# A change to a kernel

A Trainium2 kernel in raw Bass. Each change is traced through the code before it is run; then its result is given, and at the end why.

## The inputs

From the reference program:

~~~python
D_MODEL = 2048
BATCH = 1
SEQ = 256
DEPTH = 2
N_EVEN = (DEPTH + 1) // 2
N_ODD = DEPTH // 2
N_MEM = 256
RMS_EPS = 1e-6
D_FF = 4 * D_MODEL
DN_HEADS = 8
DN_HEAD_DIM = 128
DN_WIDTH = DN_HEADS * DN_HEAD_DIM
DN_CONV = 3
DN_CHUNK = 64
SC_WIDTH = D_MODEL - DN_WIDTH
SC_CONV = 3
EV_IN = 4 * DN_WIDTH + 4 * DN_HEADS + 3 * SC_WIDTH
EV_OUT = DN_WIDTH + SC_WIDTH
DSA_PATTERNS = ((128, 1), (512, 4), (2048, 16))
DSA_GROUPS = len(DSA_PATTERNS)
DSA_HEADS_PER_GROUP = 4
DSA_HEAD_DIM = 128
DSA_HEADS = DSA_GROUPS * DSA_HEADS_PER_GROUP
DSA_QKV = DSA_HEADS * DSA_HEAD_DIM
DSA_OUT = DSA_HEADS_PER_GROUP * DSA_HEAD_DIM
REL_BUCKETS = 32
REL_MAX_DIST = 1024
NEG_INF = -1e30
RW_HEADS = 8
RW_HEAD_DIM = 64
RW_WIDTH = RW_HEADS * RW_HEAD_DIM
RW_DECAY_LORA = 64
RW_AAA_LORA = 64
RW_GATE_LORA = 128
RW_SPLITS = (RW_WIDTH, RW_WIDTH, RW_WIDTH, RW_DECAY_LORA, RW_DECAY_LORA, RW_AAA_LORA, RW_AAA_LORA, RW_GATE_LORA)
RW_IN = sum(RW_SPLITS)
RW_GN_EPS = 64e-5
XA_HEADS = 4
~~~

The reference program's inputs, by name, type and shape:

~~~text
x: float32 [1, 256, 2048]
mem: float32 [1, 256, 2048]
rel_bias: float32 [32, 12]
norm_mix: float32 [2, 2048]
norm_xattn: float32 [2, 2048]
norm_mem: float32 [2, 2048]
norm_ffn: float32 [2, 2048]
xa_wq: float32 [2, 2048, 512]
xa_wk: float32 [2, 2048, 512]
xa_wv: float32 [2, 2048, 512]
xa_wo: float32 [2, 512, 2048]
xa_qn: float32 [2, 128]
xa_kn: float32 [2, 128]
ffn_w1: float32 [2, 2048, 8192]
ffn_w2: float32 [2, 8192, 2048]
ev_w_in: float32 [1, 2048, 7200]
ev_w_out: float32 [1, 2048, 2048]
dn_conv: float32 [1, 3072, 3]
dn_a_log: float32 [1, 2, 8]
dn_dt_bias: float32 [1, 2, 8]
dn_norm: float32 [1, 128]
sc_conv: float32 [1, 1024, 3]
od_w_in: float32 [1, 2048, 6528]
od_w_out: float32 [1, 1024, 2048]
ca_qn: float32 [1, 128]
ca_kn: float32 [1, 128]
rw_mu: float32 [1, 1920]
rw_w0: float32 [1, 2, 512]
rw_w2: float32 [1, 2, 64, 512]
rw_a0: float32 [1, 2, 512]
rw_a2: float32 [1, 2, 64, 512]
rw_g2: float32 [1, 128, 512]
rw_k_k: float32 [1, 512]
rw_k_a: float32 [1, 512]
rw_r_k: float32 [1, 8, 64]
rw_ln_w: float32 [1, 512]
rw_ln_b: float32 [1, 512]
~~~

## The kernel

This version passes the check below. Parts that the changes do not touch are left out, as marked.

~~~python
from contextlib import ExitStack
import concourse.bass as bass
from concourse import mybir
P = 128
D = 2048
S = 256
NT = S // P
KD = D // P
RAW = 4
SPLIT = 4
AHEAD = SPLIT
UNIT = 1024
# ... lines 13 to 21 left out
MULT, ADD, SUB, MAX = ALU.mult, ALU.add, ALU.subtract, ALU.max
# ... lines 23 to 26 left out
DSA_H = DSA_G * DSA_HG
# ... lines 28 to 35 left out
RW_F = RW_W // P
KAPPA = 0.6065306597126334
GN_EPS = 64e-5
XA_H = 4
HEAD_SCALE = float(P) ** -0.5
LEVELS = 7
FF_TURNS = 4
FF_CHUNKS = 8
FF_UNITS = 64
# ... lines 45 to 55 stand in the diff
    at, chunk, unit = {}, 0, 0
    for name, chunks, _ in GEMMS:
        at[name] = (chunk, unit)
        chunk += chunks
        unit += sum(UNITS_OF[name]) + EARLY.get(name, 0)
# ... lines 61 to 82 left out
        self.engine, self.sem, self.n = engine, sem, 0
# ... lines 84 to 87 left out
def build(nc, x_in, mem_in, stream, small, wide, masks, bias_table, rel_bias, bias_line, bias_rows, x_out):
# ... lines 89 to 93 left out
    with ctx:
# ... lines 95 to 109 left out
        mwork = place("mwork", [P, 4 * XA_H * S], offset=mem_at)
        mem_kT = [place(f"mem_kT{l}", [P, XA_H, S]) for l in range(2)]
        mem_v = [place(f"mem_v{l}", [P, NT, XA_H * P]) for l in range(2)]
# ... lines 113 to 117 left out
        split_hi = place("split_hi", [P, SPLIT, UNIT], F32R)
        split_lo = place("split_lo", [P, SPLIT, UNIT], F32R)
# ... lines 120 to 123 left out
        rwork = place("rwork", [P, 2 * SPLIT * UNIT], offset=hT_at - 8 * SPLIT * UNIT)
# ... lines 125 to 128 left out
        oT_hi = place("oT_hi", [P, XA_H, S], F32R, offset=work_at + 4 * 14336)
        oT_lo = place("oT_lo", [P, XA_H, S], F32R, offset=work_at + 4 * 15360)
# ... lines 131 to 133 left out
        bank = [ctx.enter_context(nc.psum_tensor(f"bank{i}", [P, 512], F32)) for i in range(8)]
# ... lines 135 to 162 left out
        s_hi, s_lo = sem("s_hi"), sem("s_lo")
        s_used = sem("s_used")
# ... lines 165 to 202 left out
        s_early, s_early_x = sem("s_early"), sem("s_early_x")
# ... lines 204 to 207 left out
        s_tables, s_rw, s_rtanh, s_rwm, s_rlw0, s_lw, s_rgm, s_rgs, s_ram, s_ra, s_rvt, s_rv = (
            sem(n) for n in ("s_tables", "s_rw", "s_rtanh", "s_rwm", "s_rlw0", "s_lw", "s_rgm", "s_rgs", "s_ram", "s_ra", "s_rvt", "s_rv"))
# ... lines 210 to 240 left out
        def f32(ap):
            return ap.bitcast(F32)
        def pe_keep_busy(out, n):
            for _ in range(n):
                nc.tensor.matmul(out[:, 0:256], lhsT=ident, rhs=const[:, 0:256], start=True, stop=True)
# ... lines 246 to 251 stand in the diff
                act.wait_ge(s_raw[b % RAW], turn * (FF_UNITS // 2 // RAW * 16) + (b // RAW + 1) * 16)
# ... lines 253 to 266 stand in the diff
                    write_hi(act, next_hi[0])
                next_hi[0] += 1
        def lo_upto(dve, n):
            while next_lo[0] < min(n, n_units):
                if next_lo[0] not in early_units:
                    write_lo(dve, next_lo[0])
                next_lo[0] += 1
        class Gemm:
            def __init__(self, pe, name, turn=0, turns=(FF_CHUNKS, FF_UNITS)):
                self.pe, self.turn, self.turns = pe, turn, turns
                self.chunk0, self.unit0 = starts[name]
                self.name = name
            def unit(self, n):
                u = self.unit0 + n
                self.pe.wait_ge(s_lo, self.turn * self.turns[1] + (u + 1))
                return split_hi[:, u % SPLIT], split_lo[:, u % SPLIT]
# ... lines 283 to 287 left out
            def row_chunk(self, c, lhsT, k_tiles=KD, k_ready=None, after_unit=None):
                acc = self.banks(c)
                for k in range(k_tiles):
                    if k_ready:
                        k_ready(k)
                    if k % 2 == 0:
                        w_hi, w_lo = self.unit(units_before(self.name, c) + k // 2)
                    cols = slice((k % 2) * 512, (k % 2 + 1) * 512)
                    for t in range(NT):
                        x_hi, x_lo = lhsT(k, t)
                        out = acc[t][:, :]
                        nc.tensor.matmul(out, lhsT=x_hi, rhs=w_hi[:, cols], start=k == 0, stop=False)
# ... lines 300 to 306 stand in the diff
                g = self.chunk0 + c
                self.banks(c)
                for i in range(4):
                    out = wide_bank(g, i)
                    for j in range(2):
                        w_hi, w_lo = self.unit(units_before(self.name, c) + 2 * i + j)
# ... lines 313 to 321 left out
                        m.then_inc(s_used, 1)
            def column_chunk(self, c, tiles=4, k_ready=None, after_unit=None):
                acc = self.banks(c)
                for i in range(tiles):
                    for j in range(2):
                        n = units_before(self.name, c) + 2 * i + j
# ... lines 328 to 341 left out
                        m.then_inc(s_used, used)
# ... lines 343 to 346 left out
        def chunk_done(name, c):
            return starts[name][1] + units_before(name, c + 1)
# ... lines 349 to 352 left out
        def _(sp):
# ... lines 354 to 365 left out
            with sp.Fori(1, n_units // 2 // RAW) as turn:
                for slot in range(RAW):
                    sp.wait_ge(s_lo, turn * (2 * RAW) + 2 * (slot - RAW + 1))
# ... lines 369 to 374 left out
        def pe_norm(pe, name):
            n, e = NORM_NO[name], SCALED.index(name) + 1
# ... lines 377 to 390 left out
        def act_norm(act, name, hT_free, between=None):
# ... lines 392 to 397 left out
            act.wait_ge(s_used, hT_free)
# ... lines 399 to 482 left out
        mk, mk_sq = W(16384, NT, XA_H * P), W(17408, NT, XA_H * P)
# ... lines 484 to 498 left out
        def pe_memory_keys(pe, l):
            pe.wait_ge(s_mk, l + 1)
            for h in range(XA_H):
# ... lines 502 to 506 left out
        def take_row_chunk(act, name, c, dst, scale=None):
            banks, taken = chunk_banks(name, c)
            hi_upto(act, chunk_done(name, c) + AHEAD)
            act.wait_ge(s_used, chunk_done(name, c))
            for t in range(NT):
                nc.scalar.activation(dst(t), banks[t][:, :], ACT.Copy, scale=scale(t) if scale else 1.0).then_inc(taken, 1)
# ... lines 513 to 519 left out
        def act_memory_keys(act, l):
            for b in range(2):
                act.wait_ge(s_mk_tr, 2 * l + b + 1)
                nc.scalar.activation(mem_kT[l][:, 2 * b:2 * b + 2, :], aux[2 + b][:, :].rearrange("p (h s) -> p h s", s=S),
                                     ACT.Copy).then_inc(s_mkT, 1)
        def dve_memory_squares(dve, l):
# ... lines 526 to 529 left out
            for t in range(NT):
                own = slice(XA_H * t, XA_H * t + XA_H)
                m = nc.vector.tensor_scalar(mk_ms[:, own], mk_ss[:, own], 1.0 / P, mm_em[:, t:t + 1], MULT, ADD)
# ... lines 533 to 541 left out
        xq_sq, xqT = W(8192, XA_H, S), W(9216, XA_H, S)
        xp = W(10240, NT, XA_H, S)
        xpT = W(12288, NT, XA_H, S)
        def pe_out_cross(pe, l, out_name, k_tiles, tile_of, k_ready, after_unit, early=0):
# ... lines 546 to 552 stand in the diff
            pe_turn(pe, f"xattn{l}", range(3), x)
            pe.wait_ge(s_mm, 4)
            pe_turn(pe, f"xattn{l}", range(3, 4), x)
            def in_keys(u):
# ... lines 557 to 559 left out
                elif u == 3:
                    taken_of(pe, out_name, 3)
                    pe_turn(pe, f"xattn{l}", range(6, 8), x)
            Gemm(pe, f"mem_k{l}").row_chunk(0, mT_tile, k_ready=hT_ready(pe, f"mem{l}"), after_unit=in_keys)
# ... lines 564 to 567 left out
            def in_values(u):
                if u == 1:
                    pe_cross_squares(pe, l)
                elif u == 3:
                    pe_cross_scores(pe, l)
            Gemm(pe, f"mem_v{l}").row_chunk(0, mT_tile, after_unit=in_values)
            pe_cross_mix(pe, l)
            for c in range(4):
                k_ready = None if c else lambda k: pe.wait_ge(s_xoT, 2 * l + 1 + k // 2)
                Gemm(pe, f"xa_o{l}").row_chunk(c, oT_tile, k_tiles=XA_H, k_ready=k_ready)
# ... lines 578 to 580 left out
        def pe_cross_squares(pe, l):
            pe.wait_ge(s_xq, l + 1)
            for t in range(NT):
                for h in range(XA_H):
                    m = nc.tensor.matmul(aux[0][:, t * XA_H + h:t * XA_H + h + 1],
# ... lines 586 to 598 left out
        def pe_cross_mix(pe, l):
# ... lines 600 to 612 left out
            for h in range(XA_H):
# ... lines 614 to 624 left out
        def act_out_cross(act, l, out_name):
# ... lines 626 to 637 left out
            act.wait_ge(s_used, chunk_done(out_name, 3))
# ... lines 639 to 653 left out
            act.wait_ge(s_used, chunk_done(f"xa_q{l}", 0))
# ... lines 655 to 677 left out
            act.wait_ge(s_used, chunk_done(f"mem_v{l}", 0))
            act.wait_ge(s_mm, 6)
            for t in range(NT):
                nc.scalar.activation(mem_v[l][:, t, :], banks[t][:, :], ACT.Copy, scale=mm_rs[:, t:t + 1]).then_inc(taken, 1)
# ... lines 682 to 690 left out
            for b in range(2):
                act.wait_ge(s_xo, 2 * l + b + 1)
                nc.scalar.activation(oT_hi[:, 2 * b:2 * b + 2, :], aux[b][:, :].rearrange("p (h s) -> p h s", s=S),
                                     ACT.Copy).then_inc(s_xoh, 1)
# ... lines 695 to 703 left out
        def dve_out_cross(dve, l, out_name):
            start = {n: starts[n][1] for n in (out_name, f"mem_k{l}", f"xa_q{l}", f"mem_v{l}")}
            for c in range(4):
# ... lines 707 to 713 left out
                if c in (1, 2):
                    if l == 0:
                        dve.wait_ge(s_mm, 1)
                        own = slice((c - 1) * P, c * P)
# ... lines 718 to 740 left out
            for t in range(NT):
                own = slice(XA_H * t, XA_H * t + XA_H)
# ... lines 743 to 770 left out
            for b in range(2):
                dve.wait_ge(s_xoh, 2 * l + b + 1)
                nc.vector.tensor_tensor(oT_lo[:, 2 * b:2 * b + 2, :], aux[b][:, :].rearrange("p (h s) -> p h s", s=S),
                                        f32(oT_hi[:, 2 * b:2 * b + 2, :]), SUB).then_inc(s_xoT, 1)
# ... lines 775 to 782 left out
        def dve_add_to_x(dve, name, c):
            banks, taken = chunk_banks(name, c)
            lo_upto(dve, chunk_done(name, c) + AHEAD)
            dve.wait_ge(s_used, chunk_done(name, c))
# ... lines 787 to 823 left out
        def act_ffn(act, l):
            name = f"ffn{l}"
            hi_upto(act, starts[name][1] + AHEAD)
            def one_turn(turn, last):
                for c in range(FF_CHUNKS):
# ... lines 829 to 840 left out
                    act.wait_ge(s_used, turn * FF_UNITS + chunk_done(name, c))
                    for i in range(4):
                        nc.scalar.activation(relu[:, c % 2, i * S:(i + 1) * S], wide_bank(g, i)[:, S:2 * S],
                                             ACT.Copy).then_inc(s_um, 1)
# ... lines 845 to 869 left out
        def dve_ffn(dve, l):
            name = f"ffn{l}"
            lo_upto(dve, starts[name][1] + AHEAD)
            def one_turn(turn, last):
                for c in range(FF_CHUNKS):
# ... lines 875 to 881 left out
                    if c < 4:
# ... lines 883 to 890 left out
                        nc.vector.tensor_tensor(u_lo[:, 4 * c:4 * c + 4, :].rearrange("p k s -> p (k s)"), usq[:, c],
                                                f32(u_hi[:, 4 * c:4 * c + 4, :].rearrange("p k s -> p (k s)")), SUB).then_inc(s_u, 1)
                        continue
                    banks, taken = chunk_banks(name, c)
                    dve.wait_ge(s_used, turn * FF_UNITS + chunk_done(name, c))
# ... lines 896 to 904 left out
        SMALL, MASKS, HALF = 5, LEVELS - 1, P // 2
        HALVES = [slice(0, HALF), slice(HALF, P)]
        SIDES = [(HALVES[0], HALVES[1]), (HALVES[1], HALVES[0])]
# ... lines 908 to 915 left out
        def nth(group, level, d, first=0, count=LEVELS):
# ... lines 917 to 982 left out
        def act_inv(act, group, views, between):
            _, Tt, Pm, _, Tf = views
            for level in range(1, LEVELS):
                for d in range(2):
# ... lines 987 to 989 left out
                    rows = SIDES[d][1] if level == MASKS else slice(0, P)
                    nc.scalar.activation(Pm[rows, d], aux[d][rows, 0:4 * HALF].rearrange("p (m n) -> p m n", n=HALF),
                                         ACT.Copy).then_inc(iv_ps, 1)
# ... lines 993 to 999 left out
        def dve_inv_first(dve, group, views, d):
# ... lines 1001 to 1006 left out
            nc.vector.tensor_tensor(Tt[:, d], eye, MT[group * MASKS % len(MT)][:, d], SUB).then_inc(iv_tt, 1)
            dve.wait_ge(iv_tt, nth(group, 0, d, 0, SMALL))
            nc.vector.transpose(flat(T[:, d]), flat(Tt[:, d])).then_inc(iv_t, 1)
        def dve_inv(dve, group, views, between):
            T, Tt, Pm, MT, Tf = views
            flat = lambda v: v.rearrange("p m s -> p (m s)")
            for level in range(1, LEVELS):
                for d in range(2):
# ... lines 1015 to 1022 left out
                    for j, (dst, right) in enumerate(((T, d == 1), (Tt, d == 0))[:2 if level == SMALL else 1]):
                        v = side_of(dst[:, d], level, right)
                        got = aux[d][:, (2 + j) * P:(3 + j) * P].rearrange("p (m n s) -> p m n s", m=4, s=1 << level)
# ... lines 1026 to 1076 left out
        def act_rows_hi(act):
            act.wait_ge(s_head_pe, 2)
            nc.scalar.activation(rowsT.rearrange("p d s -> p (d s)"), aux[2][:, :], ACT.Copy).then_inc(s_head_act, 1)
        def dve_rows_lo(dve):
            dst = rowsT.rearrange("p d s -> p (d s)")[32:64]
            dve.wait_ge(s_head_act, 3)
            nc.vector.tensor_tensor(dst, aux[2][32:64, :], f32(dst), SUB).then_inc(s_head_dve, 1)
# ... lines 1084 to 1191 left out
        def pe_delta_pre(pe, hp, d, piece):
# ... lines 1193 to 1203 left out
            if piece in ("cum", "mask"):
# ... lines 1205 to 1208 left out
                for i in range(2):
                    h = 2 * hp + i
                    own = pick[:, 8 * d + h:8 * d + h + 1].broadcast_to([P, P])
# ... lines 1212 to 1268 left out
        def take_turned(act, dst, first):
            act.wait_ge(s_kvt, first + 4)
            for b in range(4):
                out = dst.rearrange("p t (h e) -> p t h e", e=P)[:, :, 2 * b:2 * b + 2, :]
                nc.scalar.activation(out, aux[b][:, :].rearrange("p (t h e) -> p t h e", t=NT, e=P),
                                     ACT.Copy).then_inc(s_kv_a, 1)
        def act_even(act):
            nc.scalar.activation(ab_hi[:, :], par[:, Q["ab_w"]], ACT.Copy).then_inc(s_abw, 1)
            nc.scalar.activation(eye_r[:, :], ident, ACT.Copy)
            nc.scalar.activation(neg_r.rearrange("p d n -> p (d n)"), const[:, C["neg"]], ACT.Copy)
            nc.scalar.activation(pick[:, :], const[:, C["pick"]], ACT.Copy).then_inc(s_head_act, 1)
# ... lines 1280 to 1291 left out
            for c in range(6):
                banks, taken = chunk_banks("ev_qkv", c)
                hi_upto(act, chunk_done("ev_qkv", c) + AHEAD)
                act.wait_ge(s_used, chunk_done("ev_qkv", c))
                if c >= 2:
                    act.wait_ge(s_cv, c - 1)
                for b in range(2):
                    nc.scalar.activation(stage[c % 2][:, 2 * b:2 * b + 2, 1:S + 1],
                                         banks[b][:, :].rearrange("p (h s) -> p h s", s=S), ACT.Copy).then_inc(taken, 1)
# ... lines 1301 to 1306 left out
            for c in range(2):
                banks, taken = chunk_banks("ev_gate", c)
                hi_upto(act, chunk_done("ev_gate", c) + AHEAD)
                act.wait_ge(s_used, chunk_done("ev_gate", c))
# ... lines 1311 to 1315 left out
            def take_cgate(c):
                banks, taken = chunk_banks("ev_sc", c)
                act.wait_ge(s_used, chunk_done("ev_sc", c))
                if c:
                    wait_chunks_taken(act, starts["ev_sc"][0] + 2)
                for b in range(2):
                    nc.scalar.activation(cgate[:, 2 * b:2 * b + 2, :], banks[b][:, :].rearrange("p (h s) -> p h s", s=S),
                                         ACT.Copy).then_inc(taken, 1)
# ... lines 1324 to 1367 left out
            for b in range(4):
                nc.scalar.activation(hT_hi[:, SC_TILE[b]:SC_TILE[b] + 2, :], yscT[:, 2 * b:2 * b + 2, :], ACT.Copy).then_inc(s_ysp, 1)
# ... lines 1370 to 1373 left out
            for b in range(4):
                act.wait_ge(s_yt, b + 1)
                nc.scalar.activation(hT_hi[:, DN_TILE[b]:DN_TILE[b] + 2, :], aux[b][:, :].rearrange("p (h s) -> p h s", s=S),
                                     ACT.Copy).then_inc(s_ysp, 1)
# ... lines 1378 to 1393 left out
        def act_delta_tail(act, hp, steps):
            for step in steps:
                ready, src, dst, done = ((s_vn1, 0, vn1, s_vn1s), (s_S, 1, S1, s_Ss), (s_vn2, 1, vn2, s_vn2s))[step]
                act.wait_ge(ready, hp + 1)
                nc.scalar.activation(dst.rearrange("p d i e -> p (d i) e"), four(bank[src]), ACT.Copy).then_inc(done, 1)
# ... lines 1399 to 1413 left out
        def dve_even(dve):
# ... lines 1415 to 1419 left out
            nc.vector.tensor_tensor(ab_lo[:, :], par[:, Q["ab_w"]], f32(ab_hi[:, :]), SUB).then_inc(s_abw, 1)
# ... lines 1421 to 1456 left out
            def take_gated(c):
                banks, taken = chunk_banks("ev_sc", c)
                wait_chunks_taken(dve, starts["ev_sc"][0] + c)
                dve.wait_ge(s_used, chunk_done("ev_sc", c))
# ... lines 1461 to 1465 left out
            def take_output(c):
                banks, taken = chunk_banks("ev_sc", c)
                dve.wait_ge(s_used, chunk_done("ev_sc", c))
# ... lines 1469 to 1530 left out
            for b in range(4):
                dve.wait_ge(s_ysp, b + 1)
                nc.vector.tensor_tensor(hT_lo[:, SC_TILE[b]:SC_TILE[b] + 2, :], yscT[:, 2 * b:2 * b + 2, :],
                                        f32(hT_hi[:, SC_TILE[b]:SC_TILE[b] + 2, :]), SUB).then_inc(s_yT, 1)
# ... lines 1535 to 1539 left out
            for b in range(2):
                own = slice(4 * b, 4 * b + 4)
# ... lines 1542 to 1546 left out
                nc.vector.tensor_tensor(y_tok[:, :, own, :], y_tok[:, :, own, :], g4, MULT).then_inc(s_y, 1)
            lo_upto(dve, starts["ev_out"][1] + AHEAD + 2)
            for b in range(4):
                dve.wait_ge(s_ysp, b + 5)
                nc.vector.tensor_tensor(hT_lo[:, DN_TILE[b]:DN_TILE[b] + 2, :], aux[b][:, :].rearrange("p (h s) -> p h s", s=S),
                                        f32(hT_hi[:, DN_TILE[b]:DN_TILE[b] + 2, :]), SUB).then_inc(s_yT, 1)
# ... lines 1553 to 1583 left out
        def dve_delta_squares(dve, hp):
            dve.wait_ge(s_os, hp + 1)
            own = slice(2 * hp, 2 * hp + 2)
# ... lines 1587 to 1608 left out
        def pool_even(pool):
            pool_delta_masks(pool, 0)
            for hp in range(DN_GROUPS):
                for level in range(2, MASKS):
                    if hp == 0 and level == 4:
                        pool.wait_ge(s_used, chunk_done("ev_sc", 5))
# ... lines 1615 to 1645 left out
        def act_bias_out(act):
            for g in range(DSA_G):
                act.wait_ge(s_bias_m, g + 1)
                nc.scalar.activation(brow[:, g, :], bank[g + 1][0:DSA_HG, :], ACT.Copy).then_inc(s_bias_s, 1)
# ... lines 1650 to 1666 left out
        def pe_window(pe):
# ... lines 1668 to 1759 left out
            for n, (hg, t) in enumerate(ITEMS):
# ... lines 1761 to 1763 left out
                if n == 0:
                    wait_chunks_taken(pe, after("od_v"))
# ... lines 1766 to 1777 left out
        def act_window(act):
            act.wait_ge(s_gqk, 2)
            for c in range(3):
# ... lines 1781 to 1786 left out
                act.wait_ge(s_used, chunk_done("od_q", c))
                if c == 2:
                    act.wait_ge(s_oss, 1)
                for b in range(2):
                    v = banks[b][:, :].rearrange("p (h s) -> p h s", s=S)
                    nc.scalar.activation(oq_sq[:, c % 2, 2 * b:2 * b + 2, :], v, ACT.Square)
                    nc.scalar.activation(oq[:, 4 * c + 2 * b:4 * c + 2 * b + 2, :], v, ACT.Copy, scale=gca).then_inc(taken, 1)
# ... lines 1794 to 1808 left out
            def turned_keys(b):
                act.wait_ge(s_okt, b + 1)
                nc.scalar.activation(okT[:, 2 * b:2 * b + 2, :], aux[b % 4][:, :].rearrange("p (h s) -> p h s", s=S),
                                     ACT.Copy).then_inc(s_okT_a, 1)
# ... lines 1813 to 1843 left out
            act.wait_ge(s_used, chunk_done("od_v", 2))
            banks, taken = chunk_banks("od_v", 2)
            for t in range(NT):
                nc.scalar.activation(ov[:, t, 1024:1536], banks[t][:, :], ACT.Copy, scale=rstd[:, t:t + 1]).then_inc(taken, 1)
            act.dma_start(wide_w, wide[:, 0:2560]).then_inc(s_tables, 16)
            for n, (hg, t) in enumerate(ITEMS):
# ... lines 1850 to 1852 left out
                nc.scalar.activation(oPT[:, p, 4:6, :], bank[3][:, 0:256].rearrange("p (m s) -> p m s", s=P),
                                     ACT.Copy).then_inc(s_optT, 1)
# ... lines 1855 to 1857 left out
                nc.scalar.activation(ycT[:, hg, t * P:(t + 1) * P], bank[p][:, 0:P], ACT.Copy).then_inc(s_oyc, 1)
        def dve_window(dve):
# ... lines 1860 to 1891 left out
            for out, sums in ((oms, aux[0][:, 0:24]), (kms, kss)):
                for t in range(NT):
                    own = slice(t * DSA_H, (t + 1) * DSA_H)
# ... lines 1895 to 1904 left out
            for c, dst in enumerate((rT, krT, vrT, wagT)):
                lo_upto(dve, chunk_done("od_rw", c) + AHEAD)
                banks, taken = chunk_banks("od_rw", c)
                dve.wait_ge(s_used, chunk_done("od_rw", c))
# ... lines 1909 to 1919 left out
            def scores(n):
                hg, t = ITEMS[n]
                p, own = n % 2, osc[n % 3]
# ... lines 1923 to 1958 left out
            lo_upto(dve, starts["od_out"][1])
# ... lines 1960 to 1999 left out
        def pe_rwkv(pe):
# ... lines 2001 to 2036 left out
                                 start=True, stop=True).then_inc(s_rgm, 1)
            pe.wait_ge(s_rlw0, 4)
            pe.wait_ge(s_lw, 2)
# ... lines 2040 to 2050 stand in the diff
            for f in range(RW_F):
                def between(slot):
# ... lines 2053 to 2065 stand in the diff
                        if f and slot == RW_PE["tail"][step]:
                            pe_rwkv_tail(pe, f - 1, step)
                    if f + 1 < RW_F and slot == RW_PE["cum"]:
                        pe_rwkv_cum(pe, f + 1)
                    for d in range(2):
                        if f + 1 < RW_F and slot == RW_PE["pairs"][d]:
                            pe_rwkv_pairs(pe, f + 1, d)
# ... lines 2073 to 2079 stand in the diff
                for i in range(2):
                    for t in range(NT):
                        m = nc.tensor.transpose(aux[b][:, (2 * i + t) * P:(2 * i + t + 1) * P],
# ... lines 2083 to 2114 stand in the diff
        RW_ACT = {'tail': (0, 0, 1, 4, 5), 'pre': (1, 4), 'diag': (9, 11)}
        RW_DVE = {'state': 1, 'out': 4, 'mean': 5, 'variance': 8, 'scales': 9, 'pre': (4, 5), 'pairs': (7, 7, 9, 9), 'first': (9, 11)}
        RW_FIRST = {'keys': (1, 3, 3), 'bonus': (5, 11), 'bonus PE': 23}
        def pair_banks(f, d):
            return bank[0:2] + bank[4:6] if (f, d) == (0, 0) else bank[2:4] + bank[6:8]
        def pe_rwkv_bonus(pe):
            pe.wait_ge(s_pr, 1)
            pe.wait_ge(s_rMAT, 4)
            pe.wait_ge(s_early_x, 2)
# ... lines 2124 to 2138 left out
        def pe_rwkv_pairs(pe, f, d):
            pe.wait_ge(s_rRA, 2 * f + d + 1)
            pe.wait_ge(s_rbk, 2 * f + d + 1)
            pe.wait_ge(s_rF, 2 * f + 2)
# ... lines 2143 to 2148 stand in the diff
                        rows = slice(64 * i, 64 * i + 64)
                        m = nc.tensor.matmul(bk[:, j * 256:(j + 1) * 256], lhsT=lhs[rows, d, t, :],
                                             rhs=RA[f % 2][rows, d, t].rearrange("p k s -> p (k s)"), start=True, stop=True)
                        if j:
                            m.then_inc(s_rM, 1)
        def pe_rwkv_tail(pe, f, step):
            Tt, mat, ra = rw_Tt[f % 2], MAT[f % 2], RA[f % 2]
            both = [(d, i) for d in range(2) for i in range(2)]
            at = lambda d, i: slice((2 * d + i) * RW_N, (2 * d + i + 1) * RW_N)
            if step == 0:
                if f:
# ... lines 2160 to 2166 stand in the diff
                m.then_inc(s_rbt, 1)
                for d, i in both:
                    t1, h = FIRST_T[d], 2 * f + i
                    m = nc.tensor.matmul(bank[1][:, at(d, i)], lhsT=mat[:, d, 2 * i + t1, 2],
                                         rhs=rv[:, t1, h * RW_N:(h + 1) * RW_N], start=True, stop=True)
                m.then_inc(s_rz1, 1)
            elif step == 1:
# ... lines 2174 to 2181 left out
            elif step == 2:
# ... lines 2183 to 2189 left out
            elif step == 3:
# ... lines 2191 to 2199 left out
            elif step == 4:
# ... lines 2201 to 2220 left out
        FIRST_T = (0, 1)
        Y_BANK = (1, 1, 1, 2)
        def act_rwkv(act):
# ... lines 2224 to 2236 left out
            for t in range(NT):
                act.wait_ge(s_rgm, t + 1)
                nc.scalar.activation(gout[:, t, :], bank[2 + t][:, :], ACT.Copy).then_inc(s_rgs, 1)
# ... lines 2240 to 2263 left out
            for b in range(2):
                nc.scalar.activation(hT_hi[:, 2 * b:2 * b + 2, :], ycT[:, 2 * b:2 * b + 2, :], ACT.Copy).then_inc(s_ysp, 1)
            for b in range(2):
# ... lines 2267 to 2270 left out
                nc.scalar.activation(hT_hi[:, 4 + 2 * b:6 + 2 * b, :], aux[b][:, :].rearrange("p (h s) -> p h s", s=S),
                                     ACT.Copy).then_inc(s_ysp, 1)
            act_out_cross(act, 1, "od_out")
# ... lines 2274 to 2281 left out
        def act_rwkv_tail(act, f, step):
            c4 = lambda v: v.rearrange("p d i e -> p (d i e)")
            if step == 0:
                act.wait_ge(s_rbt, f + 1)
                nc.scalar.activation(BK.rearrange("p d k c -> p (d k) c"), four(bank[0]), ACT.Copy).then_inc(s_rBK, 1)
            elif step == 1:
                act.wait_ge(s_rz1, f + 1)
                nc.scalar.activation(c4(Z1), bank[1][:, 0:256], ACT.Copy).then_inc(s_rz1s, 1)
            else:
# ... lines 2291 to 2293 left out
                nc.scalar.activation(c4(dst), bank[src][:, 0:256], ACT.Copy, scale=scale).then_inc(done, 1)
# ... lines 2295 to 2306 left out
        def dve_rwkv(dve):
# ... lines 2308 to 2330 left out
            dve_early(dve, 1, 0)
# ... lines 2332 to 2335 left out
            for f in range(RW_F):
                def between(slot):
                    for later in range(1, RW_F):
                        if f == 0 and slot == RW_FIRST["keys"][later - 1]:
                            dve_rwkv_keys(dve, later)
# ... lines 2341 to 2350 stand in the diff
                        dve_rwkv_out(dve, f - 1)
                    if f and slot == RW_DVE["mean"]:
                        dve_rwkv_mean(dve, f - 1)
# ... lines 2354 to 2360 left out
                    for d in range(2):
                        for half in range(2):
                            if f + 1 < RW_F and slot == RW_DVE["pairs"][2 * d + half]:
# ... lines 2364 to 2376 stand in the diff
                                        f32(hT_hi[:, 2 * b:2 * b + 2, :]), SUB).then_inc(s_yT, 1)
            dve_rwkv_out(dve, RW_F - 1)
            dve_rwkv_mean(dve, RW_F - 1)
            dve_rwkv_variance(dve, RW_F - 1)
            dve_rwkv_norm(dve, 3, 1, 3)
            for b in range(2):
                dve.wait_ge(s_ysp, b + 11)
                nc.vector.tensor_tensor(hT_lo[:, 4 + 2 * b:6 + 2 * b, :], aux[b][:, :].rearrange("p (h s) -> p h s", s=S),
                                        f32(hT_hi[:, 4 + 2 * b:6 + 2 * b, :]), SUB).then_inc(s_yT, 1)
            dve_out_cross(dve, 1, "od_out")
# ... lines 2387 to 2411 left out
        def dve_rwkv_scales(dve, f):
            for d in range(2):
                t1, last, first = FIRST_T[d], (P - 1, 0)[d], (0, P - 1)[d]
                dve_step(nc.vector.reciprocal(sc0[:, d:d + 1], Fx[:, d, 1 - t1, 1, first:first + 1]))
# ... lines 2416 to 2436 left out
        def dve_rwkv_mean(dve, f):
# ... lines 2438 to 2441 left out
            dve_step(nc.vector.tensor_tensor(y, y, wide_of(gmean, f, 1), SUB))
# ... lines 2443 to 2453 left out
        def dve_rwkv_norm(dve, f, n, root):
            dve.wait_ge(s_osd, root)
            dve.wait_ge(s_pool_set, 2)
            y, own = y_heads(Ytok, f, n), slice(f * P, (f + n) * P)
# ... lines 2458 to 2460 left out
            nc.vector.tensor_tensor(Ytok[:, :, own], Ytok[:, :, own], y_add[:, :, own], ADD).then_inc(s_y, 1)
# ... lines 2462 to 2474 left out
        def pool_norm_weights(pool, step):
            row = lambda j: ln_wb[:, j].unsqueeze(1).broadcast_to([P, NT, RW_W])
            if step == 0:
                pool.wait_ge(s_bon, 1)
                pool.wait_ge(s_rv, 2)
                pool.wait_ge(s_rgs, 2)
# ... lines 2481 to 2571 left out
def constants():
    import math
    import numpy as np
    at, n = columns(CONST_COLS)
    c = np.zeros((P, n), np.float32)
    s, t = np.arange(P)[:, None], np.arange(P)[None, :]
    c[:, at["ident"]] = s == t
    half = P // 2
    own, t_ = s % half, np.arange(half)[None, :]
    level = np.zeros((P, 2, LEVELS - 1, half), np.float32)
    for n_, size in enumerate(1 << np.arange(LEVELS - 1)):
        pair = (own // (2 * size)) == (t_ // (2 * size))
        level[:, 0, n_] = pair & (own // size < t_ // size)
        level[:, 1, n_] = pair & (own // size > t_ // size)
    c[:, at["level"]] = level.reshape(P, -1)
    c[:, at["eye"]] = own == t_
    c[:, at["neg"]] = np.where(np.hstack([s <= t, s >= t]), 0.0, NEG)
    low, high = s < P // 2, s >= P // 2
    mid = [(s <= t) * 1.0 - low, (s < t) * 1.0 - low, (s >= t) * 1.0 - high, (s > t) * 1.0 - high]
    c[:, at["cum_mid"]] = np.hstack(mid)
    c[:, at["causal"]] = np.hstack([s < t, s <= t, s > t, s >= t])
    c[:, at["halves"]] = (s // RW_N) == (t // RW_N)
    c[:, at["ones"]] = 1.0
    c[:, at["half_cols"]] = np.hstack([low, high])
    c[:, at["pick"]] = (s == np.arange(16)[None, :]) | (s == 32 + np.arange(16)[None, :])
    table = np.zeros((N_BUCKETS + 1, DSA_G, 512), np.float32)
    half = N_BUCKETS // 2
    exact = half // 2
    for g, dil in enumerate(DILATIONS):
        rel = np.arange(512) - (S - 1)
        inside = (rel % dil == 0) & (np.abs(rel) <= N_SIDE * dil)
        dist = np.abs(rel)
        ratio = np.maximum(dist, exact).astype(np.float32) / np.float32(exact)
        scaled = np.log(ratio) / np.float32(math.log(MAX_DIST / exact))
        large = np.minimum(exact + (scaled * np.float32(half - exact)).astype(np.int32), half - 1)
        bucket = np.where(rel > 0, half, 0) + np.where(dist < exact, dist, large)
# ... lines 2608 to 2610 left out
def kernel(**inputs):
    import numpy as np
    import concourse.bacc as bacc
    from concourse.bass_utils import run_bass_kernel_spmd
    a = {name: np.asarray(value) for name, value in inputs.items()}
# ... lines 2616 to 2618 left out
    matrices = {
        "ev_qkv": a["ev_w_in"][0][:, :3 * DN_W],
        "ev_gate": a["ev_w_in"][0][:, 3 * DN_W:4 * DN_W],
        "ev_sc": np.hstack([sc[:, p * 1024 + h * 512:p * 1024 + h * 512 + 512] for p, h in sc_order]),
        "ev_out": np.vstack([a["ev_w_out"][0][DN_W:], a["ev_w_out"][0][:DN_W]]),
        "od_q": a["od_w_in"][0][:, :DSA_H * P],
        "od_k": a["od_w_in"][0][:, DSA_H * P:2 * DSA_H * P],
        "od_v": a["od_w_in"][0][:, 2 * DSA_H * P:3 * DSA_H * P],
        "od_rw": np.pad(rw, ((0, 0), (0, 2048 - rw.shape[1]))),
        "od_out": a["od_w_out"][0],
    }
    for l in range(2):
        matrices[f"mem_k{l}"], matrices[f"mem_v{l}"] = a["xa_wk"][l], a["xa_wv"][l]
        matrices[f"xa_q{l}"], matrices[f"xa_o{l}"] = a["xa_wq"][l], a["xa_wo"][l]
    starts, _, n_units = gemm_starts()
    stream = np.zeros((n_units, P, UNIT), np.float32)
    def row_units(w):
        k, n = w.shape
        return w.reshape(k // 256, 2, P, n // 512, 512).transpose(3, 0, 2, 1, 4).reshape(-1, P, UNIT)
# ... lines 2638 to 2640 left out
    for name, _, _ in GEMMS:
        u = starts[name][1]
        if name.startswith("ffn"):
            l, width = int(name[-1]), F_FF // FF_TURNS
            parts = []
            for i in range(FF_TURNS):
                parts.append(column_units(a["ffn_w1"][l][:, i * width:(i + 1) * width]))
                parts.append(row_units(a["ffn_w2"][l][i * width:(i + 1) * width]))
            got = np.concatenate(parts)
# ... lines 2650 to 2659 stand in the diff
    stream = stream.reshape(n_units // 2, 2, P, UNIT).transpose(0, 2, 1, 3).reshape(n_units // 2, P, BLOCK)
    tiles = lambda v: np.ascontiguousarray(v.reshape(-1, P).T)
    rows = lambda v: np.broadcast_to(v.reshape(1, -1), (P, v.size))
    at, n = columns(PARAM_COLS)
    small = np.zeros((P, n), np.float32)
# ... lines 2665 to 2670 left out
    small[:, at["dn_norm"]] = rows(a["dn_norm"][0])
    small[:, at["a_log"]], small[:, at["dt_bias"]] = rows(a["dn_a_log"][0]), rows(a["dn_dt_bias"][0])
# ... lines 2673 to 2680 left out
    wide = np.zeros((P, n), np.float32)
    wide[:, at["w2"]], wide[:, at["a2"]] = a["rw_w2"][0].reshape(P, RW_W), a["rw_a2"][0].reshape(P, RW_W)
    wide[:, at["g2"]] = a["rw_g2"][0]
    wide[:, at["w0"]] = rows(a["rw_w0"][0])
    wide[:, at["ln_w"]], wide[:, at["ln_b"]] = rows(a["rw_ln_w"][0]), rows(a["rw_ln_b"][0])
# ... lines 2686 to 2691 left out
    arrays = {f"in_{name}": np.ascontiguousarray(v) for name, v in sent.items()}
    aps = [nc.dram_tensor(name, v.shape, mybir.dt.from_np(v.dtype), kind="ExternalInput").ap()
           for name, v in arrays.items()]
# ... lines 2695 to 2700 left out
~~~

## The check

Each version is built for the chip and then run in the instruction-level simulator with its race detector on. The run must end, and the outputs must be finite and agree with the reference within bounds. A version can fail by a data race, a semaphore race, a deadlock, NaN or inf, wrong values, a read of memory that it has not written, or a refusal by the build. The simulator fills memory that was never written with NaN and refuses most reads of bytes that still belong to an earlier tile.

## Change 1, to the kernel above

~~~diff
--- before.py
+++ after.py
@@ -45,11 +45,12 @@
 GEMMS = [
     ("ev_qkv", 6, 8), ("ev_gate", 2, 8), ("ev_sc", 6, 8), ("ev_out", 4, 8),
     ("mem_k0", 1, 8), ("xa_q0", 1, 8), ("mem_v0", 1, 8), ("xa_o0", 4, 2), ("ffn0", FF_TURNS * FF_CHUNKS, 8),
-    ("od_q", 3, 8), ("od_k", 3, 8), ("od_rw", 4, 8), ("od_v", 3, 8), ("od_early", 0, ()), ("od_out", 4, (4, 2, 2, 2)),
+    ("od_q", 3, 8), ("od_k", 3, 8), ("od_rw", 4, 8), ("od_v", 3, 8), ("od_early", 0, ()), ("od_out", 4, (6, 2, 2, 4)),
     ("mem_k1", 1, 8), ("xa_q1", 1, 8), ("mem_v1", 1, 8), ("xa_o1", 4, 2), ("ffn1", FF_TURNS * FF_CHUNKS, 8),
 ]
 UNITS_OF = {name: units if isinstance(units, tuple) else (units,) * chunks for name, chunks, units in GEMMS}
-EARLY = {"od_early": 6}
+EARLY = {"od_early": 2}
+BEHIND = {"od_out": (4, 2)}
 def units_before(name, c):
     return sum(UNITS_OF[name][:c])
 def gemm_starts():
@@ -246,6 +247,8 @@
         def pe_fill(out, n):
             for _ in range(n):
                 nc.tensor.matmul(out[:, 0:P], lhsT=ident, rhs=ident, start=True, stop=True)
+        def counted(u):
+            return 1 + sum(count for name, (own, count) in BEHIND.items() if u == starts[name][1] + own - 1)
         def write_hi(act, u, turn=0):
             b = u // 2
             if u % 2 == 0:
@@ -253,14 +256,15 @@
             if u >= SPLIT:
                 act.wait_ge(s_used, turn * FF_UNITS + (u - SPLIT + 1))
             nc.scalar.activation(split_hi[:, u % SPLIT], raw[:, b % RAW, (u % 2) * UNIT:(u % 2 + 1) * UNIT],
-                                 ACT.Copy).then_inc(s_hi, 1)
+                                 ACT.Copy).then_inc(s_hi, counted(u))
         def write_lo(dve, u, turn=0):
             b = u // 2
             dve.wait_ge(s_hi, turn * FF_UNITS + (u + 1))
             nc.vector.tensor_tensor(split_lo[:, u % SPLIT], raw[:, b % RAW, (u % 2) * UNIT:(u % 2 + 1) * UNIT],
-                                    f32(split_hi[:, u % SPLIT]), SUB).then_inc(s_lo, 1)
+                                    f32(split_hi[:, u % SPLIT]), SUB).then_inc(s_lo, counted(u))
         next_hi, next_lo = [0], [0]
         early_units = {starts[name][1] + i for name, count in EARLY.items() for i in range(count)}
+        early_units |= {starts[name][1] + own + i for name, (own, count) in BEHIND.items() for i in range(count)}
         def hi_upto(act, n):
             while next_hi[0] < min(n, n_units):
                 if next_hi[0] not in early_units:
@@ -300,7 +304,7 @@
                         nc.tensor.matmul(out, lhsT=x_hi, rhs=w_lo[:, cols], start=False, stop=False)
                         m = nc.tensor.matmul(out, lhsT=x_lo, rhs=w_hi[:, cols], start=False, stop=k == k_tiles - 1)
                     if k % 2:
-                        m.then_inc(s_used, 1)
+                        m.then_inc(s_used, counted(self.unit0 + units_before(self.name, c) + k // 2))
                         if after_unit:
                             after_unit(k // 2)
             def wide_chunk(self, c, k_ready=None):
@@ -546,7 +550,8 @@
             out = Gemm(pe, out_name)
             out.row_chunk(0, tile_of, k_tiles=k_tiles, k_ready=k_ready, after_unit=after_unit)
             for c in range(1, 4):
-                out.row_chunk(c, lambda k, t: tile_of(k + early, t), k_tiles=k_tiles - early)
+                skipped = early if c < 3 else 0
+                out.row_chunk(c, lambda k, t: tile_of(k + skipped, t), k_tiles=k_tiles - skipped)
             if l == 0:
                 pe_memory_squares(pe)
             taken_of(pe, out_name, 1)
@@ -2040,11 +2045,9 @@
             pe_rwkv_cum(pe, 0)
             pe.wait_ge(s_ra, 8)
             pe.wait_ge(s_rv, 2)
-            pe.wait_ge(s_rgs, 1)
+            pe.wait_ge(s_rgs, 2)
             pe_early(pe, 1, 0, range(4))
             pe_rwkv_pairs(pe, 0, 0)
-            pe.wait_ge(s_rgs, 2)
-            pe.wait_ge(s_early_x, 1)
             pe_rwkv_pairs(pe, 0, 1)
             pe.wait_ge(s_rMAT, 1)
             pe_early(pe, 1, 1, range(4))
@@ -2053,13 +2056,11 @@
                     if f == 0 and slot in (3, 7):
                         pe.wait_ge(s_rMAT, 4)
                         pe_early(pe, 2, 0, range(2) if slot == 3 else range(2, 4))
-                    if f in (1, 2) and slot in (20, 23):
-                        pe_early(pe, f + 1, 2 - f, range(2) if slot == 20 else range(2, 4))
-                    elif slot == 20 or (f and slot == 23):
+                    if slot == 20 or (f in (1, 2) and slot == 23):
                         pe_fill(bank[0], 4 if slot == 20 else 7)
-                    if f == RW_F - 1 and slot in (2, 3, 5, 6):
+                    if f == RW_F - 1 and slot == 23:
                         pe.wait_ge(s_rMAT, 8 * RW_F)
-                        pe_early(pe, 3, 1, ((2, 3, 5, 6).index(slot),))
+                        pe_early(pe, 2, 1, range(2))
                     if f == 0 and slot == RW_FIRST["bonus PE"]:
                         pe_rwkv_bonus(pe)
                     for step in range(6):
@@ -2073,7 +2074,9 @@
                 pe_inv(pe, 4 + f, rw_inv[f % 2], [MAT[f % 2][:, d, :, 0, :] for d in range(2)], between)
             for step in range(6):
                 pe_rwkv_tail(pe, RW_F - 1, step)
-                if step < 5:
+                if step < 2:
+                    pe_early(pe, 2, 1, (2 + step,))
+                elif step < 5:
                     pe_fill(bank[7], 3)
             def turn_heads(b):
                 pe.wait_ge(s_y, b + 3)
@@ -2083,32 +2086,33 @@
                                                 Ytok[:, t, (2 * b + i) * P:(2 * b + i + 1) * P], ident)
                 m.then_inc(s_yt, 1)
             turn_heads(0)
-            pe.wait_ge(s_early_x, 6)
+            pe.wait_ge(s_early_x, 4)
             pe_out_cross(pe, 1, "od_out", 8, hT_tile, lambda k: pe.wait_ge(s_yT, 9 + k // 2),
                          lambda u: turn_heads(1) if u == 1 else None, early=XA_H)
         def early_bank(c, t):
-            return bank[{(1, 0): 2, (1, 1): 0, (2, 0): 1, (2, 1): 0, (3, 0): 0, (3, 1): 2}[c, t]]
+            return bank[{(1, 0): 3, (1, 1): 0, (2, 0): 1, (2, 1): 6}[c, t]]
+        def early_block(c):
+            return (starts["od_early"][1] if c == 1 else starts["od_out"][1] + BEHIND["od_out"][0]) // 2
         def pe_early(pe, c, t, tiles):
-            first = starts["od_early"][1] + 2 * (c - 1)
-            b = first // 2
+            b = early_block(c)
             for k in tiles:
                 if (t, k) == (0, 0):
                     pe.wait_ge(s_raw[b % RAW], (b // RAW + 1) * 16)
                 m = nc.tensor.matmul(early_bank(c, t)[:, :], lhsT=ycT[:, k, t * P:(t + 1) * P],
                                      rhs=raw[:, b % RAW, k * 512:(k + 1) * 512], start=k == 0, stop=k == XA_H - 1)
-                if (t, k) == (0, 0):
+                if (c, t, k) == (1, 0, 0):
                     m.then_inc(s_used, 2)
-                elif (t, k) == (0, 1):
+                elif (c, t, k) == (1, 0, 1):
                     m.then_inc(s_hi, 2)
-                elif (t, k) == (0, XA_H - 1):
+                elif (c, t, k) == (1, 1, XA_H - 1):
+                    m.then_inc(s_lo, 2)
+                elif k == XA_H - 1:
                     m.then_inc(s_early, 1)
-                elif (t, k) == (1, XA_H - 1):
-                    m.then_inc(s_lo, 2)
         def dve_early(dve, c, t):
-            if t == 0:
-                dve.wait_ge(s_early, c)
+            if (c, t) == (1, 1):
+                dve.wait_ge(s_lo, starts["od_early"][1] + EARLY["od_early"])
             else:
-                dve.wait_ge(s_lo, starts["od_early"][1] + 2 * c)
+                dve.wait_ge(s_early, c + t)
             cols = x[:, t, c * 512:(c + 1) * 512]
             nc.vector.tensor_tensor(cols, cols, early_bank(c, t)[:, :], ADD).then_inc(s_early_x, 1)
         RW_PE = {'tail': (0, 1, 4, 8, 9, 10), 'cum': 0, 'pairs': (15, 21)}
@@ -2143,6 +2147,8 @@
             if d and f:
                 pe.wait_ge(s_rMAT, 8 * f + 4)
             for t in range(NT):
+                if (f, d, t) == (0, 1, 1):
+                    pe.wait_ge(s_early_x, 1)
                 for j, lhs in enumerate((btl[f % 2], ktl[f % 2])):
                     for i in range(2):
                         bk = pair_banks(f, d)[2 * i + t]
@@ -2160,7 +2166,7 @@
                     pe.wait_ge(s_os, f + 4)
                 else:
                     pe.wait_ge(s_bon, 1)
-                pe.wait_ge(s_early_x, 3 + min(f, 2))
+                pe.wait_ge(s_early_x, 3)
                 for d in range(2):
                     for j, src in enumerate((btl[f % 2], ktl[f % 2])):
                         m = nc.tensor.transpose(bank[0][:, (2 * d + j) * P:(2 * d + j + 1) * P], src[:, d, FIRST_T[d], :], ident)
@@ -2341,10 +2347,8 @@
                     for step in range(2):
                         if f == 0 and slot == RW_FIRST["bonus"][step]:
                             dve_rwkv_bonus(dve, step)
-                    if f == 0 and slot in (2, 6):
-                        dve_early(dve, *((1, 1) if slot == 2 else (2, 0)))
-                    if f == RW_F - 1 and slot == 6:
-                        dve_early(dve, 3, 1)
+                    if f == 0 and slot in (8, 10):
+                        dve_early(dve, *((1, 1) if slot == 8 else (2, 0)))
                     if f and slot == RW_DVE["state"]:
                         dve_rwkv_state(dve, f - 1)
                     if f and slot == RW_DVE["out"]:
@@ -2364,13 +2368,13 @@
                                 dve_rwkv_pairs(dve, f + 1, d, range(2 * half, 2 * half + 2))
                         if f + 1 < RW_F and slot == RW_DVE["first"][d]:
                             dve_inv_first(dve, 5 + f, rw_inv[(f + 1) % 2], d)
-                    if f + 1 == RW_F and 7 <= slot < 7 + AHEAD:
+                    if f + 1 == RW_F and 7 <= slot < 6 + AHEAD:
                         lo_upto(dve, starts["od_out"][1] + slot - 6)
-                    if f in (1, 2) and slot == 11:
-                        dve_early(dve, f + 1, 2 - f)
                 dve_inv(dve, 4 + f, rw_inv[f % 2], between)
             dve_rwkv_state(dve, RW_F - 1)
             dve_rwkv_norm(dve, 0, 3, 2)
+            dve_early(dve, 2, 1)
+            lo_upto(dve, starts["od_out"][1] + AHEAD)
             for b in range(2):
                 dve.wait_ge(s_ysp, b + 9)
                 nc.vector.tensor_tensor(hT_lo[:, 2 * b:2 * b + 2, :], ycT[:, 2 * b:2 * b + 2, :],
@@ -2650,10 +2654,10 @@
         elif name in ("ev_qkv", "ev_sc", "od_q", "od_rw", "xa_q0", "xa_q1"):
             got = column_units(matrices[name])
         elif name in EARLY:
-            late, rows = "od_out", 512
-            got = np.concatenate([row_units(matrices[late][:rows, c * 512:(c + 1) * 512]) for c in range(1, 4)])
+            got = row_units(matrices["od_out"][:512, 512:1024])
         elif name == "od_out":
-            got = np.concatenate([row_units(matrices[name][512 if c else 0:, c * 512:(c + 1) * 512]) for c in range(4)])
+            parts = [(0, 1024, 0), (0, 512, 2), (512, 1024, 1), (512, 1024, 2), (0, 1024, 3)]
+            got = np.concatenate([row_units(matrices[name][a0:a1, c * 512:(c + 1) * 512]) for a0, a1, c in parts])
         else:
             got = row_units(matrices[name])
         stream[u:u + len(got)] = got
~~~

### Trace

**1. The hunks in order.**
- GEMMS and EARLY: `od_early` holds 2 units, `od_out` holds (6,2,2,4), and BEHIND marks 2 units after the first 4.
- `counted`, `write_hi`, `write_lo`, `early_units` and `row_chunk`: increments of `s_hi`, `s_lo` and `s_used`.
- `pe_out_cross`: chunk 3 uses all k tiles.
- `pe_rwkv`: waits on `s_rgs` and `s_early_x`, positions of `pe_early`, and `pe_fill` on banks 0 and 7.
- `early_bank`: (1,0) in bank 3, (1,1) in 0, (2,0) in 1, (2,1) in 6. `early_block`, `pe_early` and `dve_early` have new counts.
- `pe_rwkv_pairs`: a wait at (0,1,1). Tail step 0 waits for 3.
- `dve_rwkv`: early adds at slots 8 and 10, (2,1) after the norm, and `lo_upto` bounds.
- Host: the stream of `od_early` and `od_out`.

**2. Unit numbers.** Sums: ev_qkv 48, gate 64, sc 112, ev_out 144, mem_k0 152, xa_q0 160, mem_v0 168, xa_o0 176, ffn0 432, od_q 456, od_k 480, od_rw 512, od_v 536. `od_early` is 536–537 and `od_out` starts at 538. Own units are 538–541, raw units 542–543, chunk 1 is 544–545, chunk 2 is 546–547, chunk 3 is 548–551, and mem_k1 starts at 552, as before. The blocks are 268 (slot 0) and 542//2 = 271 (slot 3), so both raw pairs are block aligned.

**3. Does the host stream match?** Parts: rows 0–1024 of column 0 give 4 units; rows 0–512 of column block 2 give 2; rows 512–1024 of column blocks 1 and 2 give 2 each; the full column block 3 gives 4. Total 14 = 6+2+2+4. Chunk 3 reads 8 k tiles with `skipped` 0, chunks 1 and 2 read k+4. The values match.

**4. Are the skipped units counted?** `counted(541)` = 1+2 = 3, so each of `s_hi`, `s_lo` and `s_used` goes from 541 to 544. `write_hi(544)` waits for `s_used` 541, and split slot 0 was last used by unit 540. `write_hi(546)` waits for 543, and slot 2 was last used by 538. `write_lo(544)` waits for `s_hi` 545. These agree.

**5. Can a raw block be overwritten too early?** Block b waits for `s_lo` at 2(b−3). Block 272 waits for 538, which the PE gives at (1,1,3), the last read of block 268. Block 275 waits for 544, which `write_lo(541)` gives. Slots 7, 8 and 9 of the last f reach bounds 539–541, so unit 541 is written only after `dve_early(dve, 2, 1)`. That waits for `s_early` 3, whose increment is at (2,1,3). Block 271 is safe.

**6. The early counts.** `s_early`: (1,0) gives 1, (2,0) gives 2, (2,1) gives 3, and the DVE waits for c+t = 1, 2, 3. `s_early_x` reaches 1, 2, 3, 4 for (1,0), (1,1), (2,0), (2,1). Tail step 0 waits for 3 before banks 0 and 1, and `pe_out_cross` is preceded by a wait for 4. Nothing is left over.

**7. Act increments against the PE's +2 on `s_hi`.** The calls that write 538–541 stand in left-out lines. A wait for 539 could be met oddly only if the act engine reached 540 between the PE's (0,0) and (0,1) matmuls. The printed lines do not settle it.

**8. Bank 3 for (1,0).** `gout` reads `bank[2 + t]`, so bank 3 needs `s_rgs` 2, which is now waited for first. Pairs (0,0) use banks 0, 1, 4, 5. Pairs (0,1) at t=0 use banks 2 and 6, and at t=1 banks 3 and 7, after `pe.wait_ge(s_early_x, 1)`. Closed.

**9. Bank 6 for (2,1).** It starts at slot 23 of f=3 after `s_rMAT` 32, so the pairs there are consumed. The printed tail lines use banks 0 and 1, and the rest are left out. `pe_fill` there uses bank 7. No printed conflict.

**10. Bank 0 for (1,1).** The PE writes it after `s_rMAT` 1. Its reader was at DVE slot 2 and is now at slot 8: `dve_early(dve, *((1, 1) if slot == 8 else (2, 0)))`. Which later PE writes to bank 0 exist in f=0? The bonus is at slot 23, with a wait for `s_early_x` 2. But `if slot == 20 or (f in (1, 2) and slot == 23): pe_fill(bank[0], 4 ...)` also runs at f=0, slot 20, columns 0:128. It has no `s_early_x` wait in front of it.

**11. Does the inverse order them instead?** Six levels and two directions give DVE slots 0–11; PE slots run to 23, two products per direction. In the natural layout, DVE slot 8 is level 5, d=0, and PE slot 20 is the first product of level 6, d=0.
- If PE `between(20)` stands before that product, the PE has needed only level 4 results from the DVE. Slot 8 is not behind it.
- If it stands after the product, the PE has waited for level 5, d=0. Pairs (1,1) are issued at PE slot 21 and taken at DVE slot 9. With PE `between(21)` after a product that needs level 5, d=1, the DVE must call `between(9)` after its level 5, d=1 result, else the passing code would hang. So `between(8)` also follows the result that releases the PE, and the early add is unordered with the fill.

Both placements leave DVE's read of bank 0 and the PE's fill unordered. The exact `between` lines are left out, so this rests on the slot tables.

**12. Could another wait cover it?** Pairs (1,0) at slot 15 wait for `s_rRA`, produced at DVE slots 4 and 5, for `s_rF`, produced at act slots 1 and 4, and for `s_rbk`, produced by the pool. The `s_rMAT` 12 wait of pairs (1,1) is at slot 21, after the fill. The `s_rMAT` 4 waits at slots 3 and 7 concern earlier work. None reaches past DVE slot 8. The Trainium skill's PSUM page says that a TensorE write and a VectorE read of one bank and quadrant at the same time are a collision, and here the fill would also replace the partial product.

**13. Bank 1 for (2,0).** The read at slot 10 is followed by tail step 0 of f=1, guarded by the wait for 3. Later fills of bank 0 at f=1, 2 and 3 come after that wait, so only the f=0 fill is exposed.

**14. Weighing.** Unit counts, raw block reuse, the host stream and bank 3 hold. The fault met first is the unguarded `pe_fill(bank[0], 4)` at f=0, slot 20, against the late `dve_early(1, 1)`. The forecast is a data race on PSUM bank 0, with the doubt left by the unprinted slot placement.

Verdict before the run: it fails with a data race (chance of passing: 34 in 100).

### Result

The version failed with a data race.

~~~text
PsumBankConflict: PSUM bank conflict (core 0): PE WRITE(bank0) and the earlier DVE READ(bank0) both use PSUM bank 0, partitions 0-31, and nothing orders them: the earlier instruction is DVE instruction #1363 and engine PE is only synchronized with DVE instructions through #1362.
Prior Instruction I-23189 : DVE TensorTensor wait:S[s_lo]>=538 out=[dt.float32@x_49_set+2560:[[4096, 128], [1, 512]]] in=[dt.float32@x_49_set+2560:[[4096, 128], [1, 512]], dt.float32@bank0_set:[[512, 128], [1, 512]]] op=AluOpType.add  update:S[s_early_x]++1
Current Instruction I-11876 :  PE Matmult out=[dt.float32@bank0_set:[[512, 128], [1, 128]]] in=[dt.float32@const_50_set:[[2387, 128], [1, 128]], dt.float32@const_50_set:[[2387, 128], [1, 128]]] start_tensor_calc=True stop_tensor_calc=True tile_size=(128, 128) tile_position=(0, 0) 
~~~

## Trying a fix

Step 10 found it: DVE #1363, waiting for `s_lo` 538, is `dve_early(dve, 1, 1)`, and the `bank0` Matmult is the fill at f=0, slot 20. The PE is synchronized only through #1362. The fill needs `s_early_x` 2 before it.

~~~diff
--- before.py
+++ after.py
@@ -2057,4 +2057,6 @@
                         pe.wait_ge(s_rMAT, 4)
                         pe_early(pe, 2, 0, range(2) if slot == 3 else range(2, 4))
+                    if (f, slot) == (0, 20):
+                        pe.wait_ge(s_early_x, 2)
                     if slot == 20 or (f in (1, 2) and slot == 23):
                         pe_fill(bank[0], 4 if slot == 20 else 7)
~~~

The second `s_early_x` increment is #1363's own, so the wait orders the fill after the read. Its inputs were issued before the loop, and the PE already depends on #1362, just before it, so no cycle is expected. The third increment comes from the DVE too, in order. Later bank 0 fills follow the wait for 3. The risk is a hidden fault in the new `early_bank` places, mainly bank 6, or in the counts of unit 541. Chance of passing: 80 in 100.

The patched version passed the check.

The run confirms that the wait for `s_early_x` 2 orders the fill after the add, without a deadlock, and that the check finds nothing behind it. The patched version was not run on a chip. It cures the fault. It gives up only the freedom of the f=0, slot 20 fill, and of the PE instructions behind it, to start before the add; the placements and counts of the change stay. No hunk was tested alone, so the pass proves none singly.

## Why change 1 failed

The rule comes from the message and from the Trainium skill's PSUM page: a TensorE write and a VectorE read of one bank and quadrant need ordering. The fill stood in the kernel before the change. The reader's place at slot 2 protected it there, likely through later DVE results that the PE waited for.

A run on a chip can go wrong when the two overlap, by a collision. If the fill comes first, `start=True` overwrites columns 0:128 of the product before x takes it. Not run on a chip.

The trace in hindsight. The forecast was right. Step 10 decided it, and step 12 looked for a covering wait and found none. Step 10's last sentence is false if read literally: `pe.wait_ge(s_early_x, 1)` in `pe_rwkv_pairs(pe, 0, 1)` stands ahead of the fill, but it counts only the add of (1,0) and so does not order the fill after the add of (1,1). Step 11 rested on left-out `between` lines and an assumed two products per direction; the message confirms its conclusion but does not say which placement holds. Its second case also lets PE slot 21 follow a product that needs level 5, d=1. Step 7 left a doubt about the PE's +2 on `s_hi`; the patched version leaves those lines alone and passed, so the check does not object to them. Step 9's bank 6 also rested partly on left-out tail lines and passed likewise.

To carry over. When a change moves the reader of a PSUM bank later, check every access to that bank by another engine that is meant to come after the read, warm-up fills included, for a wait that can be met only after the read is done. The wait may count the reader's own increment, or one that is itself ordered after the read.
